# A change to a kernel

A Trainium2 kernel in raw Bass. Each change is traced through the code before it is run; then its result is given, and at the end why.

## The inputs

From the reference program:

~~~python
D_MODEL = 1024
BATCH = 1
SEQ = 1024
DEPTH = 1
DEC_BATCH = 8
DEC_SEQ = 4
PAST_LEN = 8192
PAGE_SIZE = 128
HEAD_DIM = 64
N_HEADS = 8
D_ATTN = N_HEADS * HEAD_DIM
D_CONV = D_MODEL - D_ATTN
CONV_WIDTH = 3
WINDOWS = (128, 512, 2048)
DILATIONS = (1, 4, 16)
MAX_WINDOW = max(WINDOWS)
Q_BLOCK = 128
D_IN = 3 * D_ATTN + 3 * D_CONV
D_FF = -(-8 * D_MODEL // (3 * 256)) * 256
RMS_EPS = 1e-6
ATTN_SCALE = HEAD_DIM ** -0.5
NEG_INF = -1e30
kernel_name = "hymba_longnet_shortconv_step"
_drawn_inputs = setup_inputs
def setup_inputs(seed: int = 0) -> dict:
    key = jax.random.key(seed)
    ks = jax.random.split(key, 16)
    f32 = jnp.float32
    n_buf = min(MAX_WINDOW, PAST_LEN)
    def nrm(k, shape, scale):
        return jax.random.normal(k, shape, f32) * scale
    return {
        'x_prompt': nrm(ks[0], (BATCH, SEQ, D_MODEL), 1.0),
        'x_sample': nrm(ks[1], (DEC_BATCH, DEC_SEQ, D_MODEL), 1.0),
        'state_attn_k': nrm(ks[2], (DEPTH, DEC_BATCH, n_buf, N_HEADS, HEAD_DIM), 1.0),
        'state_attn_v': nrm(ks[3], (DEPTH, DEC_BATCH, n_buf, N_HEADS, HEAD_DIM), 1.0),
        'state_conv': nrm(ks[4], (DEPTH, DEC_BATCH, CONV_WIDTH - 1, D_CONV), 1.0),
        'norm_mix_g': 1.0 + nrm(ks[5], (DEPTH, D_MODEL), 0.01),
        'w_in': nrm(ks[6], (DEPTH, D_MODEL, D_IN), D_MODEL ** -0.5),
        'w_conv': nrm(ks[7], (DEPTH, CONV_WIDTH, D_CONV), CONV_WIDTH ** -0.5),
        'w_out': nrm(ks[8], (DEPTH, D_ATTN + D_CONV, D_MODEL), (D_ATTN + D_CONV) ** -0.5),
        'norm_ffn_g': 1.0 + nrm(ks[9], (DEPTH, D_MODEL), 0.01),
        'w_gate': nrm(ks[10], (DEPTH, D_MODEL, D_FF), D_MODEL ** -0.5),
        'w_up': nrm(ks[11], (DEPTH, D_MODEL, D_FF), D_MODEL ** -0.5),
        'w_down': nrm(ks[12], (DEPTH, D_FF, D_MODEL), D_FF ** -0.5),
        'norm_final_g': 1.0 + nrm(ks[13], (D_MODEL,), 0.01),
    }
def setup_inputs(seed=0):
    import zlib
    import numpy as np
    out = dict(_drawn_inputs(seed))
    spreads = {}
    factors = {'norm_mix_g': 3.827,
     'norm_ffn_g': 39.864,
     'norm_final_g': 30.028,
     'state_attn_k': 2.942,
     'state_attn_v': 3.572}
    for name, (base, spread) in spreads.items():
        noise = np.random.default_rng([zlib.crc32(name.encode()), seed]).standard_normal(out[name].shape)
        drawn = base * np.exp(spread * noise) if base else spread * noise
        out[name] = __import__('jax').numpy.asarray(drawn.astype(out[name].dtype))
    for name, factor in factors.items():
        out[name] = (out[name] * factor).astype(out[name].dtype)
    return out
~~~

## The kernel

This version passes the check below. Parts that the changes do not touch are left out, as marked.

~~~python
from contextlib import ExitStack
import numpy as np
import concourse.bass as bass
from concourse import mybir
F32 = mybir.dt.float32
F32R = mybir.dt.float32r
I32 = mybir.dt.int32
I16 = mybir.dt.int16
ALU = mybir.AluOpType
ACT = mybir.ActivationFunctionType
AX = mybir.AxisListType
P = 128
# ... lines 13 to 15 left out
NB, NT = 8, 4
SAMP = NB * NT
TOK = PROMPT + SAMP
NC = 3
CH = TOK // NC
HEADS, HD = 8, 64
# ... lines 22 to 33 left out
HALF = ROW // 2
# ... lines 35 to 39 left out
RING = 3
# ... lines 41 to 46 left out
def f32(ap):
    return ap.bitcast(F32)
def build(nc, xT, w, gains, taps, conv_state, state_k, state_v, yT, kT, v_out, conv_tail):
    with ExitStack() as ctx:
        def sb(name, shape, dt=F32):
            return ctx.enter_context(nc.sbuf_tensor(name, shape, dt))
        def sem(name):
            return ctx.enter_context(nc.semaphore(name))
        with nc.sbuf_tensor("late", [P, 2, KT, TOK], F32) as late:
            pass
        act_hi = sb("act_hi", [P, KT, TOK], F32R)
        act_lo = sb("act_lo", [P, KT, TOK], F32R)
# ... lines 59 to 68 left out
        s_turn = sb("s_turn", [P, 8, P])
        work = sb("work", [P, 4244])
        age_i = sb("age_i", [P, 1024], I16)
        ident = sb("ident", [P, P])
        ones = sb("ones", [P, P])
# ... lines 74 to 78 left out
        row_neg, row_sum, row_rec = (sb(n, [P, 8]) for n in ("row_neg", "row_sum", "row_rec"))
        k_s = sb("k_s", [P, 4, SAMP])
        v_s = sb("v_s", [SAMP, DA])
        q_blk = sb("q_blk", [P, 4, NB, NT * HEADS])
# ... lines 83 to 88 left out
        head_mask = sb("head_mask", [P, HEADS, HD])
# ... lines 90 to 112 left out
        o_b = resid[:, 0:512]
        stack = [resid[:, 5376:8448], late[:, 1, 4:8, :].rearrange("p k t -> p (k t)")[:, 0:3072]]
        st_q = [s[:, 0:1024] for s in stack]
        st_k = [s[:, 1024:2048] for s in stack]
        st_v = [s[:, 2048:3072].rearrange("p (k e) -> p k e", k=KT) for s in stack]
# ... lines 118 to 123 stand in the diff
            if i == 0:
                return out32[:, :, :].rearrange("p a t -> p (a t)")[:, 1024 + P * h:1024 + P * h + P]
            if i == 1:
                return s_turn[:, 2 * h:2 * h + 2, :].rearrange("p a t -> p (a t)")
            base, room = ((3840, 768), (0, 896), (1792, 1024))[(i - 2) % 3]
            return resid[:, base + room * h:base + room * h + n]
        ps = ctx.enter_context(nc.psum_tensor("ps", [P, 8, 512], F32))
        q_d = nc.dram_tensor("q_d", [4, P, TOK], F32).ap()
        consts_in = sem("consts_in")
        x_in = [sem(f"x_in{k}") for k in range(KT)]
        w_in = [sem(f"w_in{i}") for i in range(STAGE)]
        rows_stored = [sem(f"rows_stored{i}") for i in range(OUT_RING)]
        k_ld, v_ld = [sem("k_ld0"), sem("k_ld1")], [sem("v_ld0"), sem("v_ld1")]
        qk_in, v_in = [sem("qk_in0"), sem("qk_in1")], [sem("v_in0"), sem("v_in1")]
        x2_in = [sem(f"x2_in{k}") for k in range(KT)]
        y_out = sem("y_out")
        made = sem("made")
# ... lines 141 to 156 stand in the diff
        kept, own_put = sem("kept"), sem("own_put")
        c_used, b_used, tail_done = sem("c_used"), sem("b_used"), sem("tail_done")
# ... lines 159 to 165 stand in the diff
        def norm_slot(which, i):
            return sq6[i % 6] if which == 0 else out32[:, 2 + i % 2, :]
        def cols(c):
            return slice(CH * c, CH * (c + 1))
        def fill_tiles(f):
            t, h, k0, nk = FILLS[f]
            return (p_turn[h][t // 2 % 2][:, k0:k0 + nk, P * (t % 2):P * (t % 2) + P],
                    ps[:, 4 + f % 3, 0:P * nk].rearrange("p (k t) -> p k t", k=nk))
        @block.sync
        def _(sp):
            def unit(u, slot=None):
                if slot is not None or u >= STAGE:
                    sp.wait_ge(w_split, 2 * (u - STAGE) + 2)
                s = u % STAGE if slot is None else slot
                sp.dma_start(w_stage[:, s, :], w[u]).then_inc(w_in[s], 16)
            unit(0)
            sp.dma_start(g_sb[:, :, :], gains).then_inc(consts_in, 16)
            sp.dma_start(taps_sb[:, :, :], taps).then_inc(consts_in, 16)
            sp.dma_start(cst_sb[:, :, :, :], conv_state).then_inc(consts_in, 16)
            for k in range(KT):
                sp.dma_start(res[:, k, :], xT[:, k, :]).then_inc(x_in[k], 16)
            for u in range(1, 4):
                unit(u)
            def load_keys(m):
                b, hp = divmod(m, 4)
                if m >= 2:
                    sp.wait_ge(s_scored, m - 1)
                sp.dma_start(k_ring[m % 2][:, :, SAMP * (1 - b):SAMP * (1 - b) + KEYS],
                             state_k[hp, :, 4 * b:4 * b + 4, :]).then_inc(k_ld[m % 2], 16)
            def load_values(n):
                b, i = divmod(n, KBLK)
                if n >= 2:
                    sp.wait_ge(s_pv, n - 1)
                sp.dma_start(v_ring[n % 2], state_v[i, :, 4 * b:4 * b + 4, :]).then_inc(v_ld[n % 2], 16)
            for u in range(QK_UNITS):
                for j in range(NC * u, NC * u + NC):
                    n, c = QK_ORDER[j]
                    sp.wait_ge(job_copied, j + 1)
                    sp.dma_start((q_d[n] if n < 4 else kT[n - 4])[:, cols(c)],
                                 out32[:, j % OUT_RING, :]).then_inc(rows_stored[j % OUT_RING], 16)
                unit(u + 4)
                if u in FIRST_KEYS_BEHIND:
                    sp.wait_ge(y_done, NC * KT)
                    load_keys(FIRST_KEYS_BEHIND.index(u))
            for i in range(V_JOBS):
                j, vb, tt = QK_JOBS + i, i // VT, i % VT
                m = P if tt < VT - 1 else SAMP
                sp.wait_ge(job_copied, j + 1)
                sp.dma_start(v_out[tt * P:tt * P + m, 256 * vb:256 * vb + 256],
# ... lines 215 to 219 left out
                if i in SCORES_BEHIND:
                    load_keys(SCORES_BEHIND.index(i) + 2)
            unit(15)
            sp.wait_ge(job_done, QK_JOBS + V_JOBS)
# ... lines 224 to 248 left out
            def load_queries_keys(g):
                sp.dma_start(st_q[g % 2], q_d[g, :, 0:PROMPT]).then_inc(qk_in[g % 2], 16)
                sp.dma_start(st_k[g % 2], kT[g, :, 0:PROMPT]).then_inc(qk_in[g % 2], 16)
            def load_pair_values(g):
                sp.dma_start(st_v[g % 2], v_out[0:PROMPT, P * g:P * g + P].rearrange("(k p) n -> p k n", p=P)
                             ).then_inc(v_in[g % 2], 16)
            for s in range(OUT_RING):
                sp.wait_ge(rows_stored[s], 16 * ROWS_STORED[s])
            sp.wait_ge(s_scored, 8)
            sp.wait_ge(s_biased, 2)
# ... lines 259 to 261 left out
            sp.wait_ge(job_done, IN_JOBS)
            load_queries_keys(1)
            load_pair_values(1)
            for g in (2, 3):
                unit(25 + g)
                sp.wait_ge(scored, KT * (g - 1))
                load_queries_keys(g)
                sp.wait_ge(pv_done, 4 * (g - 1))
                load_pair_values(g)
            sp.wait_ge(turned, fills_through(STEPS - 1))
            for k in range(KT):
                sp.dma_start(res[:, k, :], xT[:, k, :]).then_inc(x2_in[k], 16)
            for u in range(OUT0 + 3 + STAGE, 37):
                unit(u)
            with sp.Fori(0, 10) as it:
                for s in range(6):
                    unit(6 * it + 37 + s, (37 + s) % STAGE)
            unit(97)
            for i in range(NC * KT):
                c, k = divmod(i, KT)
                sp.wait_ge(y_done, 2 * NC * KT + i + 1)
                sp.dma_start(yT[:, k, cols(c)], res[:, k, cols(c)]).then_inc(y_out, 16)
            sp.wait_ge(tail_done, 4)
            sp.dma_start(conv_tail, tail_sb[:, :, :]).then_inc(y_out, 16)
            sp.wait_ge(y_out, 16 * (NC * KT + 1))
        @block.gpsimd
        def _(pool):
            chain = Chain(pool, pool_chain)
            chain(pool.memset(ident[:, :], 0.0))
            pool.memset(ones[:, :], 1.0).then_inc(made, 1)
            chain(pool.affine_select(out=ident[:, :], in_=ident[:, :], compare_op=ALU.not_equal, fill=1.0,
                                     base=0, pattern=[[-1, P]], channel_multiplier=1))
            def split(u, slot, stage, arrived, released, hi=None, lo=None):
                pool.wait_ge(w_in[stage], arrived)
                if released is not None:
                    pool.wait_ge(job_done, released)
                    pool.tensor_tensor(gate_cell[:, 0:1], ones[:, 0:1], ones[:, 0:1], ALU.mult)
# ... lines 299 to 301 left out
                pool.tensor_tensor(lo, w_stage[:, stage, :], f32(hi), ALU.subtract).then_inc(w_split, 1)
# ... lines 303 to 310 left out
            pool.iota(head_i, pattern=[[1, HEADS], [0, HD]], base=0, channel_multiplier=0)
# ... lines 312 to 315 left out
            pool.memset(q_blk[:, :, :, :], 0.0).then_inc(q_zeroed, 1)
            straight(1)
            straight(2)
            for i in range(1, NC * KT, 2):
                c, k = divmod(i, KT)
                pool.wait_ge(hi_done, i + 1)
                pool.tensor_tensor(act_lo[:, k, cols(c)], norm_slot(0, i), f32(act_hi[:, k, cols(c)]),
                                   ALU.subtract).then_inc(pool_lo, 1)
            def conv_low(p):
                pool.wait_ge(conv_hi, p + 1)
                pool.tensor_tensor(pair_lo[:, p, :], acc_c, f32(pair_hi[:, p, :]), ALU.subtract).then_inc(conv_lo, 1)
            for u in range(3, OUT0 + 1):
# ... lines 328 to 347 stand in the diff
                    return
                for i in range(NC * half, NC * half + NC):
                    f, c = divmod(i, NC)
                    pool.wait_ge(hid_hi, 12 * it + 6 * g + i + 1)
                    pool.tensor_tensor(pair_lo[:, 2 * (g % 2) + f, cols(c)], silu[:, f, cols(c)],
                                       f32(pair_hi[:, 2 * (g % 2) + f, cols(c)]), ALU.subtract).then_inc(hid_lo, 1)
            pool.wait_ge(pv_done, STEPS // 2)
# ... lines 355 to 366 left out
            for j, (n, c) in enumerate(LAST_ORDER):
                pool.wait_ge(h_sq, NC * KT + j + 1)
                if n == 0:
                    pool.tensor_copy(ssum[:, cols(c)], sq6[j % 6]).then_inc(last_ss, 1)
                else:
                    pool.wait_ge(last_ss, j)
                    pool.tensor_tensor(ssum[:, cols(c)], ssum[:, cols(c)], sq6[j % 6], ALU.add).then_inc(last_ss, 1)
        @block.tensor
        def _(pe):
# ... lines 376 to 382 left out
            def tile_job(bank, c, slot):
                for k in range(KT):
                    mm = three_pass(ps[:, bank, 0:CH], slot, k, slice(P * k, P * k + P),
                                    act_hi[:, k, cols(c)], act_lo[:, k, cols(c)], k == 0, k == KT - 1)
                mm.then_inc(job_done, 1)
            pe.wait_ge(made, 1)
            for k in range(KT):
                pe.wait_ge(sq_done, k + 1)
                for c in range(NC):
                    mm = pe.matmul(ps[:, c, 0:CH], ones[:, :], sq[k % 2][:, cols(c)], start=(k == 0), stop=(k == KT - 1))
                mm.then_inc(ss_done, 1)
# ... lines 394 to 402 left out
            def sample_scores(m):
# ... lines 404 to 409 left out
                for half in range(2):
                    for j in range(4):
                        mm = pe.matmul(ps[32 * j:32 * j + 32, half, 0:HALF], q_blk[:, hp, 4 * b + j, :],
                                       k_ring[m % 2][:, j, HALF * half:HALF * half + HALF], start=(hp == 0), stop=(hp == 3))
                mm.then_inc(s_scored, 1)
            def sample_turn(b):
                first, own = SAMP * (1 - b), KEYS * b
                pe.wait_ge(s_exped, b + 1)
                for i in range(KBLK):
                    mm = pe.transpose(ps[:, i // 4, P * (i % 4):P * (i % 4) + P],
                                      s_row[:, first + P * i:first + P * i + P], ident[:, :])
                pe.transpose(ps[0:SAMP, 1, 384:512], s_row[:, own:own + SAMP], ident[:, :]).then_inc(s_turned, 1)
            def sample_own_values(b):
# ... lines 423 to 426 left out
                for j in range(4):
                    pe.matmul(ps[32 * j:32 * j + 32, 2, :], s_turn[0:SAMP, 7, 32 * j:32 * j + 32], v_s[:, :],
                              start=True, stop=False)
            def sample_values(n):
                b, i = divmod(n, KBLK)
                pe.wait_ge(v_ld[n % 2], 16 * (n // 2 + 1))
                for j in range(4):
                    mm = pe.matmul(ps[32 * j:32 * j + 32, 2, :], s_turn[:, i, 32 * j:32 * j + 32], v_ring[n % 2][:, j, :],
                                   start=False, stop=(i == KBLK - 1))
                mm.then_inc(s_pv, 1)
            def sample_channels(b):
                pe.wait_ge(s_weighed, b + 1)
                for n in range(4):
                    mm = pe.matmul(ps[:, 2, 16 * n:16 * n + 16], o_b[:, P * n:P * n + P], sel_t[:, :],
                                   start=True, stop=True)
                mm.then_inc(s_chan, 1)
            for i in range(V_JOBS):
                j, vb, tt = QK_JOBS + i, i // VT, i % VT
                m = P if tt < VT - 1 else SAMP
                tk = slice(P * tt, P * tt + m)
# ... lines 447 to 449 left out
                for k in range(KT):
                    u = QK_UNITS + 2 * vb + k // 4
                    hi, lo = (last_hi, last_lo) if u == CONV0 - 1 else (w_hi[:, u % RING], w_lo[:, u % RING])
                    wc = slice(256 * (k % 4), 256 * (k % 4) + 256)
                    out = ps[0:m, IN_BANK + i % 6, 0:256]
                    pe.matmul(out, act_hi[:, k, tk], hi[:, wc], start=(k == 0), stop=False)
                    pe.matmul(out, act_hi[:, k, tk], lo[:, wc], start=False, stop=False)
                    mm = pe.matmul(out, act_lo[:, k, tk], hi[:, wc], start=False, stop=(k == KT - 1))
                mm.then_inc(job_done, 1)
                if i in SCORES_BEHIND:
                    sample_scores(SCORES_BEHIND.index(i))
            def scores(t):
# ... lines 462 to 472 left out
                for half in range(1 if n <= 512 else 2):
                    width = min(n - 512 * half, 512)
                    for h in range(2):
                        r = slice(HD * h, HD * h + HD)
                        mm = pe.matmul(ps[:, 2 * h + half, 0:width], st_q[g % 2][r, P * i:P * i + P],
                                       st_k[g % 2][r, 512 * half:512 * half + width], start=True, stop=True)
                mm.then_inc(scored, 1)
            def turn(t):
                for f in range(fills_through(t - 1), fills_through(t)):
                    h, k0, nk = FILLS[f][1:]
# ... lines 483 to 489 stand in the diff
                    mm.then_inc(turned, 1)
            def values(u, part):
                g, i = u // 4, 2 * (u % 4) + 1
                half = (i + 1) // 2
                if part == 0:
                    pe.wait_ge(v_in[g % 2], 16 * (g // 2 + 1))
                    pe.wait_ge(act_copied, copied_through(2 * u + 1, 0))
# ... lines 497 to 503 stand in the diff
                        r = slice(HD * h, HD * h + HD)
                        mm = pe.matmul(ps[r, 7, qs], st_v[g % 2][:, k, r], p_turn[h][u % 2][:, k, qs],
                                       start=(k == 0), stop=(k == i))
                if part:
                    mm.then_inc(pv_done, 1)
            def out_job(j):
                n, c = OUT_ORDER[j]
                unit_ready(OUT0 + n)
                if j < 2:
                    pe.wait_ge(biased, 2 * STEPS)
                if j >= 6:
                    pe.wait_ge(h_done, j - 5)
                if j == 2:
                    pe.wait_ge(act_copied, copied_through(STEPS - 1, 0))
                    pe.wait_ge(dve_copied, copied_through(STEPS - 1, 1))
                for i, k in enumerate((4, 5, 6, 7, 0, 1, 2, 3)):
                    hi, lo = (act_hi, act_lo) if k < 4 else (pair_hi, pair_lo)
                    if k == 3 and n == 0:
                        pe.wait_ge(mix_lo, STEPS // 2 - 2 + c)
                    mm = three_pass(ps[:, j % 6, 0:CH], (OUT0 + n) % RING, k, slice(P * k, P * k + P),
                                    hi[:, k % 4, cols(c)], lo[:, k % 4, cols(c)], i == 0, i == KT - 1)
                mm.then_inc(job_done, 1)
            def conv_bank_free(cj):
                if cj < 0:
                    pe.wait_ge(job_copied, QK_JOBS + 12 + conv_bank(cj) - IN_BANK + 1)
                    return
                p, r = divmod(cj, 9)
                pe.wait_ge((h_copied, c_used, b_used)[r // NC], NC * p + r % NC + 1)
            for cj in range(CONV_JOBS):
                n, c = divmod(cj, NC)
                if c == 0:
                    unit_ready(CONV0 + n)
                conv_bank_free(cj - CONV_RING)
                tile_job(conv_bank(cj), c, n % RING)
                if cj == 1:
                    sample_turn(0)
                if cj == 3:
                    pe.wait_ge(job_copied, QK_JOBS + V_JOBS)
                    sample_own_values(0)
                if cj in VALUES_BEHIND:
                    sample_values(VALUES_BEHIND.index(cj))
                for m in range(4):
                    if cj == LATE_SCORES_BEHIND[m]:
                        sample_scores(4 + m)
                if cj == 16:
                    sample_channels(0)
                if cj == 17:
                    sample_turn(1)
                if cj == 19:
                    sample_own_values(1)
                if cj in LATE_VALUES_BEHIND:
# ... lines 555 to 563 stand in the diff
            pe.wait_ge(b_used, 12)
            for t in range(2, STEPS):
                scores(t)
                turn(t - 2)
                if t >= 4:
                    values((t - 4) // 2, t % 2)
            pe.wait_ge(conv_lo, 4)
            pe.wait_ge(s_mixed, 2)
            turn(STEPS - 2)
            values(STEPS // 2 - 2, 0)
            out_job(0)
            turn(STEPS - 1)
            values(STEPS // 2 - 2, 1)
            out_job(1)
            values(STEPS // 2 - 1, 0)
            values(STEPS // 2 - 1, 1)
            def sum_of_squares(which, c):
                pe.wait_ge((h_ss, last_ss)[which], chunk_end(which, c))
                if which == 0 and c == 2:
                    pe.wait_ge(mean_sq, NC + 1)
                bank = 6 + c % 2 if which == 0 else c
                pe.matmul(ps[:, bank, 0:CH], ones[:, :], ssum[:, cols(c)], start=True, stop=True).then_inc(ss_all, 1)
            for j in range(2, NC * KT):
                out_job(j)
                if j in SUMS_BEHIND:
                    sum_of_squares(0, SUMS_BEHIND.index(j))
            def gate_up(it, g, first=False):
# ... lines 591 to 598 left out
                for n in range(2 if first else 0, 4):
                    u = FFN0 + n if first else FFN0 + 6 * g - 2 + n
                    unit_ready(12 * it + u)
                    for c in range(NC):
                        if n >= 2:
                            i = FIRST_GATES.index((n - 2, c)) if first else 3 * (n - 2) + c
# ... lines 605 to 608 left out
            def down(it, g, last=False):
# ... lines 610 to 616 left out
                for i in range(NC * KT):
# ... lines 618 to 623 left out
                    for f in range(2):
                        hi, lo = (last_hi, last_lo) if last and f else (w_hi[:, (u0 + f) % RING], w_lo[:, (u0 + f) % RING])
                        hi, lo = hi[:, P * n:P * n + P], lo[:, P * n:P * n + P]
                        out = ps[:, 6 + i % 2, 0:CH]
# ... lines 628 to 630 left out
                        mm = pe.matmul(out, lo, x_hi, start=False, stop=(f == 1))
                    mm.then_inc(job_done, 1)
                    if last and i in LAST_SUMS_BEHIND:
                        sum_of_squares(1, LAST_SUMS_BEHIND.index(i))
# ... lines 635 to 643 left out
        def _(act):
            def copy(out, in_):
                return act.activation(out, in_, ACT.Copy)
# ... lines 647 to 649 left out
            def normal_hi(which, c):
                for k in range(KT):
                    i = KT * c + k
                    act.wait_ge(y_done, NC * KT * which + i + 1)
                    copy(act_hi[:, k, cols(c)], norm_slot(which, i)).then_inc(hi_done, 1)
# ... lines 655 to 663 left out
            for j in range(QK_JOBS + V_JOBS):
# ... lines 665 to 669 left out
                if j < QK_JOBS:
                    copy(out32[:, j % OUT_RING, :], ps[:, IN_BANK + j % 6, 0:CH]).then_inc(job_copied, 1)
                else:
# ... lines 673 to 675 left out
                    if tt == VT - 1:
                        copy(v_s[:, 256 * vb:256 * vb + 256], ps[0:m, IN_BANK + i % 6, 0:256]).then_inc(v_kept, 1)
                    copy(out32[0:m, j % OUT_RING, 0:256], ps[0:m, IN_BANK + i % 6, 0:256]).then_inc(job_copied, 1)
# ... lines 679 to 682 left out
            def sample_turned(b):
# ... lines 684 to 686 left out
                copy(s_turn[:, 0:4, :], ps[:, 0, :].rearrange("p (i r) -> p i r", i=4)).then_inc(s_copied, 1)
                copy(s_turn[:, 4:7, :], ps[:, 1, 0:384].rearrange("p (i r) -> p i r", i=3)).then_inc(s_copied, 1)
                copy(s_turn[0:SAMP, 7, :], ps[0:SAMP, 1, 384:512]).then_inc(s_copied, 1)
            def conv_gates(p):
# ... lines 691 to 694 left out
                for c in range(NC):
                    cj = 9 * p + c
                    act.wait_ge(job_done, QK_JOBS + V_JOBS + cj + 1)
                    copy(h_c[:, cols(c)], ps[:, conv_bank(cj), 0:CH]).then_inc(h_copied, 1)
            def conv_high(p):
                act.wait_ge(b_used, NC * p + NC)
                copy(pair_hi[:, p, :], acc_c).then_inc(conv_hi, 1)
# ... lines 702 to 712 left out
            def exponential(t, h):
                x = 2 * (t % 4) + h
                act.wait_ge(biased, 2 * t + h + 1)
                act.activation(prow(t, h), prow(t, h), ACT.Exp, scale=-1.0, bias=row_neg[:, x:x + 1],
                               accum_out=row_sum[:, x:x + 1]).then_inc(exped, 1)
            def turned_copies(t, h):
                for f in range(fills_through(t - 1), fills_through(t)):
                    if copies(f)[0] == 0 and FILLS[f][1] == h:
                        act.wait_ge(turned, f + 1)
                        if t >= 4:
                            act.wait_ge(pv_done, t // 2 - 1)
# ... lines 724 to 742 stand in the diff
                act.wait_ge(h_done, NC * KT * which + j + 1)
                if j >= 6:
                    act.wait_ge((h_ss, last_ss)[which], j - 5)
                act.activation(sq6[j % 6], res[:, n, cols(c)], ACT.Square).then_inc(h_sq, 1)
            for j in range(NC * KT):
                square(0, j)
                if j in SUMS_BEHIND:
                    take_root(1, SUMS_BEHIND.index(j))
                    normal_hi(1, SUMS_BEHIND.index(j))
            take_root(1, 2)
            normal_hi(1, 2)
            def gates(it, g, first=False):
                job = OUT_JOB0 + 24 if first else 72 * it + FFN_JOB0 + 36 * g
                for i in range(6):
# ... lines 757 to 760 left out
                    act.activation(silu[:, f, cols(c)], ps[:, 3 * f + c, 0:CH], ACT.Silu).then_inc(silu_done, 1)
                for i in range(6):
# ... lines 763 to 766 left out
                    copy(pair_hi[:, 2 * (g % 2) + f, cols(c)], silu[:, f, cols(c)]).then_inc(hid_hi, 1)
# ... lines 768 to 771 left out
            for j in range(NC * KT):
                square(1, j)
                if j - 1 in LAST_SUMS_BEHIND:
                    take_root(2, LAST_SUMS_BEHIND.index(j - 1))
            take_root(2, 2)
        @block.vector
        def _(dve):
            chain = Chain(dve, dve_chain)
            def count_steps(out, age, age_n, n_i, a, b, scale):
                yield chain(dve.tensor_scalar(n_i, age_n, 3, None, ALU.bitwise_and))
                yield chain(dve.tensor_scalar(b, n_i, 0.0, None, ALU.is_equal))
                yield chain(dve.scalar_tensor_tensor(a, age, 512.0, b, ALU.is_le, ALU.mult))
# ... lines 784 to 786 left out
                yield chain(dve.scalar_tensor_tensor(b, age, 2048.0, b, ALU.is_le, ALU.mult))
                yield chain(dve.tensor_tensor(a, a, b, ALU.add))
                yield chain(dve.scalar_tensor_tensor(a, age, 0.0, a, ALU.is_ge, ALU.mult))
                yield chain(dve.tensor_scalar(b, a, 0.0, MASKED * scale, ALU.is_equal, ALU.mult))
                yield chain(dve.tensor_scalar(out, a, 2.0, LN2 * scale, ALU.is_equal, ALU.mult))
                yield chain(dve.tensor_tensor(out, out, b, ALU.add))
                yield chain(dve.tensor_scalar(b, a, 3.0, LN3 * scale, ALU.is_equal, ALU.mult))
                yield chain(dve.tensor_tensor(out, out, b, ALU.add))
            def row_constants():
# ... lines 796 to 799 left out
                chain(dve.tensor_scalar(slope_i[:, :], row_f[:, 3:4], -2.0 ** 23, 129 * 2.0 ** 23, ALU.mult, ALU.add))
                chain(dve.tensor_scalar(slope_n[:, :], slope_i[:, :].bitcast(F32), -1.0, None, ALU.mult))
                chain(dve.tensor_scalar(head_mask[:, :, :], head_i, row_f[:, 3:4], None, ALU.is_equal))
                chain(dve.tensor_scalar(sel_t[:, :], col_i[:, :], row_f[:, 1:2], None, ALU.is_equal))
            def key_steps():
                token, turn = row_f[:, 1:2], row_f[:, 2:3]
                own = key_age.rearrange("p (n k) -> p n k", k=SAMP)[:, 0:30:29, :]
                ok = key_a.rearrange("p (n k) -> p n k", k=SAMP)[:, 0:30:29, :]
                yield chain(dve.tensor_scalar(key_age[:, SAMP:SAMP + KEYS], key_i[:, :], turn, None, ALU.add))
                yield chain(dve.tensor_scalar(own, own_i[:, :, :], token, None, ALU.add))
                yield chain(dve.tensor_scalar(ok, own, turn, None, ALU.is_le))
                yield chain(dve.scalar_tensor_tensor(own, own, 1.0, ok, ALU.add, ALU.mult))
                yield chain(dve.tensor_scalar(own, own, 1.0, None, ALU.subtract))
                yield chain(dve.tensor_copy(key_t, key_age))
                yield from count_steps(key_bias, key_age, key_t, key_n, key_a, key_b, 8.0)
                yield chain(dve.scalar_tensor_tensor(key_bias, key_age, slope_n[:, 0:1], key_bias, ALU.mult, ALU.add))
# ... lines 816 to 819 left out
            def mean_square(which, c):
# ... lines 821 to 825 left out
                dve.tensor_scalar(rstd[:, cols(c)], ps[:, bank, 0:CH], 1.0 / D, EPS, ALU.mult, ALU.add).then_inc(mean_sq, 1)
            def normal(which, c, k, dst):
# ... lines 828 to 830 left out
                dve.scalar_tensor_tensor(dst, res[:, k, cols(c)], g_sb[:, which, k:k + 1], rstd[:, cols(c)],
                                         ALU.mult, ALU.mult).then_inc(y_done, 1)
            def norm(which, c):
                def low(i):
# ... lines 835 to 838 left out
                    dve.tensor_tensor(act_lo[:, k, cols(c)], norm_slot(which, i), f32(act_hi[:, k, cols(c)]),
                                      ALU.subtract).then_inc(lo_done, 1)
# ... lines 841 to 859 left out
            def put_own(m):
                b, hp = divmod(m, 4)
                if m >= 2:
                    dve.wait_ge(s_scored, m - 1)
                dve.tensor_copy(k_ring[m % 2][:, :, KEYS * b:KEYS * b + SAMP],
                                k_s[:, hp, :].unsqueeze(1).broadcast_to([P, 4, SAMP])).then_inc(own_put, 1)
            for j in range(QK_JOBS + V_JOBS):
                dve.wait_ge(job_copied, j + 1)
                src = out32[:, j % OUT_RING, :]
                if j < QK_JOBS and QK_ORDER[j][1] == NC - 1:
# ... lines 870 to 872 left out
                    if n < 4:
                        for hh in range(2):
                            r = slice(HD * hh, HD * hh + HD)
                            dve.tensor_copy(q_blk[r, n, :, :].rearrange("p b (t h) -> p b t h", t=NT)[:, :, :, 2 * n + hh],
# ... lines 877 to 884 left out
                if j - QK_JOBS in SCORES_BEHIND:
                    put_own(SCORES_BEHIND.index(j - QK_JOBS) + 2)
# ... lines 887 to 889 left out
            def sample_biased(b):
                dve.wait_ge(s_scored, 4 * b + 4)
# ... lines 892 to 896 left out
                dve.tensor_tensor_reduce(
                    s_row.rearrange("p (a n) -> p a n", a=2), ps[:, 0:2, 0:HALF],
                    key_bias[:, SAMP * b:SAMP * b + ROW].rearrange("p (a n) -> p a n", a=2), -HD ** -0.5, 3e38,
                    ALU.add, ALU.min, s_neg[:, b:b + 1]).then_inc(s_biased, 1)
            def sample_weighed(b):
                dve.wait_ge(s_pv, KBLK * (b + 1))
                dve.wait_ge(s_scored, 8)
                chain(dve.reciprocal(s_rec[:, b:b + 1], s_sum[:, b:b + 1]))
                dve.scalar_tensor_tensor(o_b, ps[:, 2, :], s_rec[:, b:b + 1],
                                         head_mask[:, :, :].rearrange("p h d -> p (h d)"), ALU.mult,
                                         ALU.mult).then_inc(s_weighed, 1)
            def sample_kept(b):
                dve.wait_ge(s_chan, b + 1)
                dve.tensor_copy(o_s[:, :, 16 * b:16 * b + 16],
                                ps[:, 2, 0:64].rearrange("p (n t) -> p n t", n=4)).then_inc(s_kept, 1)
            def conv_gated(p):
                for c in range(NC):
                    cj = 9 * p + NC + c
                    dve.wait_ge(job_done, QK_JOBS + V_JOBS + cj + 1)
                    dve.wait_ge(h_copied, NC * p + c + 1)
                    gate = ps[:, conv_bank(cj), 0:CH]
                    if c < NC - 1:
                        dve.tensor_tensor(u_c[:, 2 + CH * c:2 + CH * c + CH], gate, h_c[:, cols(c)],
                                          ALU.mult).then_inc(c_used, 1)
                    else:
                        n = CH - SAMP
                        chain(dve.tensor_tensor(u_c[:, 2 + CH * c:2 + PROMPT], gate[:, 0:n], h_c[:, CH * c:PROMPT], ALU.mult))
                        dve.tensor_tensor(u_s[:, :, 2:6], gate[:, n:CH].rearrange("p (b t) -> p b t", b=NB),
                                          h_c[:, PROMPT:].rearrange("p (b t) -> p b t", b=NB),
                                          ALU.mult).then_inc(c_used, 1)
                chain(dve.tensor_copy(u_s[:, :, 0:2], cst_sb[:, p, :, :]))
                dve.wait_ge(c_used, NC * p + NC)
            def conv_taps(p):
# ... lines 930 to 932 left out
                for k in range(3):
                    w_k = taps_sb[:, p, k:k + 1]
                    for acc, u in ((acc_c[:, 0:PROMPT], u_c[:, k:k + PROMPT]), (acc_s, u_s[:, :, k:k + NT])):
                        if k == 0:
                            chain(dve.tensor_scalar(acc, u, w_k, None, ALU.mult))
                        else:
                            chain(dve.scalar_tensor_tensor(acc, u, w_k, acc, ALU.mult, ALU.add))
# ... lines 940 to 942 left out
            def conv_out(p, c):
                cj = 9 * p + 2 * NC + c
                dve.wait_ge(job_done, QK_JOBS + V_JOBS + cj + 1)
                dve.tensor_tensor(acc_c[:, cols(c)], ps[:, conv_bank(cj), 0:CH], acc_c[:, cols(c)],
                                  ALU.mult).then_inc(b_used, 1)
            def head_bias(g, h):
                chain(dve.scalar_tensor_tensor(bias_h[h][g % 2], age_i[:, :], -8.0 * SLOPE[2 * g + h], count8,
                                               ALU.mult, ALU.add))
            def biased_scores(t, h):
                i, x = t % KT, 2 * (t % 4) + h
                n = P * (i + 1)
                dve.tensor_tensor_reduce(
                    prow(t, h), ps[:, 2 * h:2 * h + 2, :].rearrange("p a b -> p (a b)")[:, 0:n],
                    bias_h[h][t // KT % 2][:, 896 - P * i:1024], -HD ** -0.5, 3e38, ALU.add, ALU.min,
                    row_neg[:, x:x + 1]).then_inc(biased, 1)
            def reciprocals(t):
                x = 2 * (t % 4)
                dve.wait_ge(exped, 2 * t + 2)
                dve.reciprocal(row_rec[:, x:x + 2], row_sum[:, x:x + 2]).then_inc(rec_done, 1)
            def turned_copies(t):
                for f in range(fills_through(t - 1), fills_through(t)):
                    if copies(f)[0] == 1:
                        dve.wait_ge(turned, f + 1)
# ... lines 966 to 976 stand in the diff
                    if last_use(t) is not None:
                        dve.wait_ge(turned, fills_through(last_use(t)))
                    biased_scores(t, 0)
                if 1 <= t <= STEPS:
                    reciprocals(t - 1)
# ... lines 982 to 988 stand in the diff
                    if t == 3:
                        dve.wait_ge(conv_lo, 4)
                    head_bias(t // KT + 1, t % KT - 3)
            sample_biased(0)
            conv_gated(0)
# ... lines 994 to 1003 left out
            sample_kept(0)
# ... lines 1005 to 1007 left out
            conv_gated(2)
            conv_taps(2)
            conv_out(2, 0)
            conv_out(2, 1)
# ... lines 1012 to 1021 stand in the diff
            step(1)
            conv_out(3, 2)
            dve.wait_ge(job_done, IN_JOBS)
            dve.wait_ge(s_kept, 2)
            dve.tensor_copy(act_hi[:, 0:4, PROMPT:TOK], o_s[:, :, :]).then_inc(s_mixed, 1)
            dve.wait_ge(s_mixed, 1)
            dve.tensor_tensor(act_lo[:, 0:4, PROMPT:TOK], o_s[:, :, :], f32(act_hi[:, 0:4, PROMPT:TOK]),
# ... lines 1029 to 1036 stand in the diff
                if which == 0:
                    dve.wait_ge(x2_in[n], 16)
                bank = j % 6 if which == 0 else 6 + j % 2
                dve.tensor_tensor(res[:, n, cols(c)], ps[:, bank, 0:CH], res[:, n, cols(c)],
                                  ALU.add).then_inc(h_done, 1)
            def add_squares(j):
# ... lines 1043 to 1046 left out
                else:
                    dve.wait_ge(h_ss, OUT_ORDER.index((n - 1, c)) + 1)
                    dve.tensor_tensor(ssum[:, cols(c)], ssum[:, cols(c)], sq6[j % 6], ALU.add).then_inc(h_ss, 1)
            for j in range(NC * KT):
# ... lines 1051 to 1053 left out
                if j in SUMS_BEHIND:
                    mean_square(1, SUMS_BEHIND.index(j))
                    norm(1, SUMS_BEHIND.index(j))
# ... lines 1057 to 1059 left out
            def hidden_of(it, g, first=False):
                job = OUT_JOB0 + 24 + 6 if first else 72 * it + FFN_JOB0 + 36 * g + 6
                for i in range(6):
                    f, c = divmod(i, NC)
                    dve.wait_ge(job_done, job + i + 1)
                    dve.wait_ge(silu_done, 12 * it + 6 * g + (FIRST_GATES.index((f, c)) if first else i) + 1)
                    dve.tensor_tensor(silu[:, f, cols(c)], ps[:, 3 * f + c, 0:CH], silu[:, f, cols(c)],
                                      ALU.mult).then_inc(hidden, 1)
            hidden_of(0, 0, first=True)
            with dve.Fori(0, 5) as it:
                for g in (1, 2):
                    hidden_of(it, g)
                    for i in range(NC * KT):
                        n, c = divmod(i, NC)
                        dve.wait_ge(job_done, 72 * it + FFN_JOB0 + 36 * g + 12 + i + 1)
                        dve.tensor_tensor(res[:, n, cols(c)], ps[:, 6 + i % 2, 0:CH], res[:, n, cols(c)],
                                          ALU.add).then_inc(added, 1)
            tiles = []
            for j in range(NC * KT):
# ... lines 1079 to 1081 left out
                if j - 1 in LAST_SUMS_BEHIND:
                    c = LAST_SUMS_BEHIND.index(j - 1)
# ... lines 1084 to 1090 left out
class Chain:
    def __init__(self, eng, sem):
        self.eng, self.sem, self.base, self.n = eng, sem, 0, 0
    def __call__(self, ins):
        ins.then_inc(self.sem, 1)
        self.n += 1
        self.eng.wait_ge(self.sem, self.base + self.n)
# ... lines 1098 to 1112 left out
STEPS = 4 * KT
# ... lines 1114 to 1126 left out
def jobs_through(u):
    if u < QK_UNITS:
        return QK_ORDER.index((u, NC - 1)) + 1
# ... lines 1130 to 1133 left out
    if u < FFN0:
        return IN_JOBS + OUT_ORDER.index((u - OUT0, NC - 1)) + 1
    if u < FFN0 + 2:
        return IN_JOBS + len(OUT_ORDER) + FIRST_GATES.index((u - FFN0, NC - 1)) + 1
# ... lines 1138 to 1147 left out
def conv_bank(cj):
    return 3 + cj % CONV_RING
def kept_through(j):
    return sum((2 if n < 4 else 1) for n, c in QK_ORDER[:j + 1] if c == NC - 1)
ROWS_STORED = [len(range(s, QK_JOBS + V_JOBS, OUT_RING)) for s in range(OUT_RING)]
def fills():
    out = []
    for t in range(STEPS):
        i = t % KT
        out += [(t, h, 0, min(i + 1, 4)) for h in range(2)]
        if i >= 4:
            out += [(t, h, 4, i - 3) for h in range(2)]
    return out
FILLS = fills()
def fills_through(t):
    return sum(1 for f in FILLS if f[0] <= t)
def copies(f):
    by = 1 if FILLS[f][2] else 0
    return by, sum(1 for g in FILLS[:f + 1] if (1 if g[2] else 0) == by)
def copied_through(t, by):
    return sum(1 for f in FILLS if f[0] <= t and (1 if f[2] else 0) == by)
# ... lines 1169 to 1195 left out
def kernel(x_prompt, x_sample, state_attn_k, state_attn_v, state_conv, norm_mix_g, w_in, w_conv, w_out,
# ... lines 1197 to 1220 left out
    k = k.transpose(2, 0, 1).reshape(TOK, HEADS, HD)
    v = v.reshape(TOK, HEADS, HD)
    tail = tail.transpose(2, 1, 0).reshape(18, D - DA)
    return (a(y[:PROMPT])[None], a(y[PROMPT:]).reshape(NB, NT, D),
            a(k[:PROMPT])[None, None], a(v[:PROMPT])[None, None], a(tail[:2])[None, None],
            a(k[PROMPT:]).reshape(1, NB, NT, HEADS, HD), a(v[PROMPT:]).reshape(1, NB, NT, HEADS, HD),
            a(tail[2:]).reshape(1, NB, 2, D - DA))
~~~

## The check

Each version is built for the chip and then run in the instruction-level simulator with its race detector on. The run must end, and the outputs must be finite and agree with the reference within bounds. A version can fail by a data race, a semaphore race, a deadlock, NaN or inf, wrong values, a read of memory that it has not written, or a refusal by the build. The simulator fills memory that was never written with NaN and refuses most reads of bytes that still belong to an earlier tile.

## Change 1, to the kernel above

~~~diff
--- before.py
+++ after.py
@@ -118,6 +118,8 @@
         late_p = late[:, 0, 4:8, :].rearrange("p k t -> p (k t)")
         p_turn = [[v_buf[:, b, :].rearrange("p (k t) -> p k t", k=KT) for b in range(2)],
                   [late_p[:, 2048 * b:2048 * b + 2048].rearrange("p (k t) -> p k t", k=KT) for b in range(2)]]
+        recip = [[q_blk[:, t, 4 * h:4 * h + 4, :].rearrange("p b x -> p (b x)") for h in range(2)] for t in range(4)]
+        o_mixed = [s_turn[:, 4 + 2 * b:6 + 2 * b, :].rearrange("p a t -> p (a t)") for b in range(2)]
         def prow(t, h):
             i = t % KT
             n = P * (i + 1)
@@ -141,16 +143,17 @@
         w_split = sem("w_split")
         pool_chain = sem("pool_chain")
         pool_lo = sem("pool_lo")
-        normed, last_ss = sem("normed"), sem("last_ss")
+        spread, last_ss = sem("spread"), sem("last_ss")
         conv_lo, q_zeroed = sem("conv_lo"), sem("q_zeroed")
         ss_done, ss_all = sem("ss_done"), sem("ss_all")
         job_done = sem("job_done")
         s_scored, s_turned, s_pv, s_chan = sem("s_scored"), sem("s_turned"), sem("s_pv"), sem("s_chan")
-        scored, turned, pv_done = sem("scored"), sem("turned"), sem("pv_done")
+        scored, turned, pv_done, rec_spread = sem("scored"), sem("turned"), sem("pv_done"), sem("rec_spread")
         sq_done, root, hi_done = sem("sq_done"), sem("root"), sem("hi_done")
         job_copied, h_copied, conv_hi = sem("job_copied"), sem("h_copied"), sem("conv_hi")
         s_exped, s_copied = sem("s_exped"), sem("s_copied")
         exped, act_copied, mix_hi, v_kept = sem("exped"), sem("act_copied"), sem("mix_hi"), sem("v_kept")
+        rec_copied = sem("rec_copied")
         h_sq, silu_done, hid_hi = sem("h_sq"), sem("silu_done"), sem("hid_hi")
         dve_chain = sem("dve_chain")
         mean_sq, y_done, lo_done = sem("mean_sq"), sem("y_done"), sem("lo_done")
@@ -159,7 +162,7 @@
         tables_done = sem("tables_done")
         s_biased, s_weighed, s_kept, s_mixed = sem("s_biased"), sem("s_weighed"), sem("s_kept"), sem("s_mixed")
         biased, rec_done = sem("biased"), sem("rec_done")
-        dve_copied, mix_lo = sem("dve_copied"), sem("mix_lo")
+        dve_copied, mixed, mix_lo = sem("dve_copied"), sem("mixed"), sem("mix_lo")
         h_done, h_ss = sem("h_done"), sem("h_ss")
         hidden, hid_lo, added = sem("hidden"), sem("hid_lo"), sem("added")
         block = ctx.enter_context(nc.Block())
@@ -328,20 +331,33 @@
                 straight(u)
                 if u >= CONV0 + 5 and (u - CONV0 - 5) % 3 == 0:
                     conv_low((u - CONV0 - 5) // 3)
-            def normalise(t):
+            def spread_reciprocals(t):
                 pool.wait_ge(rec_done, t + 1)
+                if t == 0:
+                    pool.wait_ge(s_scored, 8)
+                if t >= 4:
+                    pool.wait_ge(rec_spread, (t - 4) // 2 + 1)
                 for h in range(2):
                     x = 2 * (t % 4) + h
-                    pool.tensor_scalar(prow(t, h), prow(t, h), row_rec[:, x:x + 1], None, ALU.mult).then_inc(normed, 1)
-            normalise(0)
-            normalise(1)
+                    pool.tensor_scalar(recip[t % 4][h], ident[:, :], row_rec[:, x:x + 1], None, ALU.mult).then_inc(spread, 1)
+            def mixed_low(u):
+                g, q = u // 4, 256 * (u % 4)
+                pool.wait_ge(mix_hi, u + 1)
+                pool.tensor_tensor(act_lo[:, g, q:q + 256], o_mixed[u % 2], f32(act_hi[:, g, q:q + 256]),
+                                   ALU.subtract).then_inc(mix_lo, 1)
+            spread_reciprocals(0)
+            spread_reciprocals(1)
             conv_low(3)
             for t in range(2, STEPS):
-                normalise(t)
+                spread_reciprocals(t)
+                if t % 2 == 0 and t >= 6:
+                    mixed_low((t - 6) // 2)
                 if t == KT:
                     straight(OUT0 + 1)
                 if t == 2 * KT:
                     straight(OUT0 + 2)
+            for u in range(STEPS // 2 - 3, STEPS // 2):
+                mixed_low(u)
             def hidden_low(it, u):
                 g, half = lows_behind(u)
                 if g is None:
@@ -483,7 +499,7 @@
                     if f >= 3:
                         copied, n = copies(f - 3)
                         pe.wait_ge((act_copied, dve_copied)[copied], n)
-                    pe.wait_ge(normed, 2 * t + h + 1)
+                    pe.wait_ge(exped, 2 * t + h + 1)
                     for k in range(nk):
                         mm = pe.transpose(ps[:, 4 + f % 3, P * k:P * k + P],
                                           prow(t, h)[:, P * (k0 + k):P * (k0 + k) + P], ident[:, :])
@@ -497,7 +513,13 @@
                     if copied_through(2 * u + 1, 1):
                         pe.wait_ge(dve_copied, copied_through(2 * u + 1, 1))
                     if u:
-                        pe.wait_ge(mix_lo, u)
+                        pe.wait_ge(mixed, u)
+                    pe.wait_ge(spread, 4 * u + 4)
+                    for x in range(4):
+                        r = slice(HD * (x % 2), HD * (x % 2) + HD)
+                        mm = pe.matmul(ps[r, 7, 256 + P * (x // 2):384 + P * (x // 2)], ones[:, r],
+                                       recip[(2 * u + x // 2) % 4][x % 2], start=True, stop=True)
+                    mm.then_inc(rec_spread, 1)
                 for k in range(half * part, half * part + half):
                     qs = slice(P, 256) if k == i else slice(0, 256)
                     for h in range(2):
@@ -555,9 +577,9 @@
                     sample_values(KBLK + LATE_VALUES_BEHIND.index(cj))
                 if cj == 31:
                     sample_channels(1)
-                if cj == 32:
+                if cj == 33:
                     scores(0)
-                if cj == 33:
+                if cj == 34:
                     scores(1)
             pe.wait_ge(h_copied, 12)
             pe.wait_ge(c_used, 12)
@@ -724,19 +746,27 @@
                         copy(*fill_tiles(f)).then_inc(act_copied, 1)
             def mixed_high(u):
                 g, q = u // 4, 256 * (u % 4)
-                act.wait_ge(pv_done, u + 1)
-                copy(act_hi[:, g, q:q + 256], ps[:, 7, 0:256]).then_inc(mix_hi, 1)
+                act.wait_ge(mixed, u + 1)
+                copy(act_hi[:, g, q:q + 256], o_mixed[u % 2]).then_inc(mix_hi, 1)
+            def reciprocals_copy(u):
+                act.wait_ge(rec_spread, u + 1)
+                if u >= 2:
+                    act.wait_ge(mix_lo, u - 1)
+                copy(o_mixed[u % 2], ps[:, 7, 256:512]).then_inc(rec_copied, 1)
             for t in range(STEPS + 2):
-                if t % 2 == 0 and t >= 6:
-                    mixed_high((t - 6) // 2)
+                if t % 2 == 1 and t >= 5:
+                    reciprocals_copy((t - 5) // 2)
                 for h in range(2):
                     if t >= 2:
                         turned_copies(t - 2, h)
                     if t < STEPS:
                         exponential(t, h)
+                if t % 2 == 0 and t >= 6:
+                    mixed_high((t - 6) // 2)
                 if t == 1:
                     conv_high(3)
             mixed_high(STEPS // 2 - 2)
+            reciprocals_copy(STEPS // 2 - 1)
             mixed_high(STEPS // 2 - 1)
             def square(which, j):
                 n, c = H_ORDERS[which][j]
@@ -966,11 +996,10 @@
                         if t >= 4:
                             dve.wait_ge(pv_done, t // 2 - 1)
                         dve.tensor_copy(*fill_tiles(f)).then_inc(dve_copied, 1)
-            def mixed_low(u):
-                g, q = u // 4, 256 * (u % 4)
-                dve.wait_ge(mix_hi, u + 1)
-                dve.tensor_tensor(act_lo[:, g, q:q + 256], ps[:, 7, 0:256], f32(act_hi[:, g, q:q + 256]),
-                                  ALU.subtract).then_inc(mix_lo, 1)
+            def mixed_out(u):
+                dve.wait_ge(pv_done, u + 1)
+                dve.wait_ge(rec_copied, u + 1)
+                dve.tensor_tensor(o_mixed[u % 2], ps[:, 7, 0:256], o_mixed[u % 2], ALU.mult).then_inc(mixed, 1)
             def step(t):
                 if t < STEPS:
                     dve.wait_ge(scored, t + 1)
@@ -982,7 +1011,7 @@
                 if t < STEPS:
                     biased_scores(t, 1)
                 if t % 2 == 0 and t >= 6:
-                    mixed_low((t - 6) // 2)
+                    mixed_out((t - 6) // 2)
                 if t >= 2:
                     turned_copies(t - 2)
                 if t < STEPS - KT and t % KT in (3, 4):
@@ -1012,10 +1041,10 @@
             conv_out(2, 2)
             sample_weighed(1)
             conv_gated(3)
+            sample_kept(1)
             conv_taps(3)
             head_bias(0, 0)
             head_bias(0, 1)
-            sample_kept(1)
             conv_out(3, 0)
             step(0)
             conv_out(3, 1)
@@ -1029,8 +1058,8 @@
                               ALU.subtract).then_inc(s_mixed, 1)
             for t in range(2, STEPS + 2):
                 step(t)
-            mixed_low(STEPS // 2 - 2)
-            mixed_low(STEPS // 2 - 1)
+            mixed_out(STEPS // 2 - 2)
+            mixed_out(STEPS // 2 - 1)
             def add_product(which, j):
                 n, c = H_ORDERS[which][j]
                 dve.wait_ge(job_done, (OUT_JOB0, LAST_JOB0)[which] + j + 1)
~~~

### Trace

1. Hunks in order.
 - `recip` views `q_blk` as 4 slots × 2 heads × 128 columns. `o_mixed` views `s_turn[:, 4:8]` as two 256-column buffers.
 - Semaphores: `normed` leaves; `spread`, `rec_spread`, `rec_copied` and `mixed` come in.
 - Pool: `normalise` becomes `spread_reciprocals`, and `mixed_low` moves here from Vector.
 - PE `turn` waits on `exped`. PE `values` gains four matmuls into `ps[:, 7, 256:512]`. `scores(0)` and `scores(1)` move to cj 33 and 34.
 - ACT: `mixed_high` reads `o_mixed`, and `reciprocals_copy` reads `ps[:, 7, 256:512]`.
 - DVE: `mixed_out` replaces `mixed_low`. `sample_kept(1)` moves ahead of `conv_taps(3)`.

2. `recip` bytes. `q_blk` is `[P, 4, 8, 32]`, so `[:, t, 4*h:4*h+4, :]` gives 4 × 32 = 128 columns, matching `ident`. The old readers are the eight `sample_scores`; Pool waits `s_scored, 8` at t == 0, which orders its first overwrite. For reuse, t=4 waits `rec_spread` 1, which follows PE's reads of slots 0 and 1; t=6 waits 2; t=31 waits 27//2+1 = 14, and `values(13)` read slots 26%4=2 and 27%4=3. Correct for t=31, slot 3.

3. `o_mixed` bytes. `prow` with i == 1 takes `s_turn[:, 0:4]`, and `o_mixed` takes 4:8, so they are disjoint. The old readers are `sample_values` and `sample_own_values` on PE, earlier than `rec_spread` in PE order, and the Trainium skill states that matmuls complete in program order. ACT's first write waits for `rec_spread` 1. Reuse at u=2 waits `mix_lo` 1, which is Pool's last read of buffer 0; at u=15 it waits 14, meaning `mixed_low(13)` is done. Both are covered.

4. Arithmetic. `ones[:, r]` against `ident * row_rec` sums each column to the reciprocal of that query, on 64 partitions. x%2 selects the head rows and x//2 the even or odd query tile, as in the `values` columns 0:128 and 128:256. Unnormalised exponentials are at most about 1, because the bias is the row extreme. Scaling after the value product gives the same result.

5. Does the overwriting of `row_rec` lose its order now that PE's turn does not wait for Pool? `reciprocals(2u+4)` runs in `step(2u+5)`, after `scored` reaches 2u+6. PE issues `scores(2u+5)` after `values(u, 0)`, which waited `spread, 4 * u + 4`. So Pool has read slots 2u and 2u+1 first.

6. `act_lo` readers: PE dropped its wait on `mix_lo` in `values`. `out_job(0)` reads k = 0, 1, 2 before the wait at k == 3. It follows `values(14, 0)`, which waits `mixed` 14; `mixed_out(13)` waits `rec_copied` 14; `reciprocals_copy(13)` waits `mix_lo` 12, which covers u = 0..11, all of g = 0..2. The k = 3 waits of 14, 15 and 16 cover u = 12..15. This stays ordered.

7. Deadlock, first trips. `step(1)` gives `rec_done` 1 and `step(2)` gives 2, so `spread` reaches 4. PE at t=4 runs `values(0, 0)`, giving `rec_spread` 1. ACT at t=5 copies; PE at t=5 gives `pv_done` 1; DVE `step(6)` gives `mixed` 1; ACT at t=6 gives `mix_hi` 1, and Pool at t=6 gives `mix_lo` 1. PE at t=6 needs `mixed` 1 and `spread` 8, both reachable.
 Middle, u=7: PE at t=18 needs `mixed` 7 from `step(18)`, which needs `scores(18)`, issued before it, and `rec_copied` 7 from ACT at t=17, which needs `mix_lo` 5 from Pool at t=14.
 Last: `values(15, 0)` needs `mixed` 15 from the tail `mixed_out(14)`, fed by `reciprocals_copy(14)` at ACT t=33. That copy needs `mix_lo` 13 from Pool at t=30, before the 13..15 tail. No cycle.

8. Moved scores. `scores(0)` uses banks 0 and 2. `sample_kept(1)` needs `s_chan` 2, issued at cj 31, while `conv_gated(3)` before it needs jobs 30..32, so it can run. `conv_out(3, 0)` needs job 33 and `conv_out(3, 1)` job 34, both issued before `scores(1)`; `step(1)` comes before `conv_out(3, 2)`. No cycle among the printed waits. Lines 462 to 472, the head of `scores`, are left out.

9. Bank 7 under three engines. In `values(u, 0)` PE waits `mixed, u`, writes columns 256:512 and increments `rec_spread`. With no further wait it starts `ps[r, 7, qs]` for k = 0 .. half-1. ACT is released by exactly that increment: `act.wait_ge(rec_spread, u + 1)`, then `copy(o_mixed[u % 2], ps[:, 7, 256:512])`.
 Does PE's `start=True` spoil the reciprocals? It clears bits over the bank, not data, and nothing accumulates onto 256:512 afterwards. The values are safe.
 Does anything keep PE's writes off the bank during ACT's read? `rec_copied` is waited on only by DVE in `mixed_out`. PE's next related wait is `mixed, u + 1`, in the next `values(…, 0)`. For u=0 PE writes k=0 (half = 1) on partitions 0-63 and 64-127, while ACT reads all 128 partitions of the same bank. For u=3, half = 4 gives eight matmuls, and part 1 follows too.
 The Trainium skill's PSUM page says a TensorE write and a ScalarE read of one bank × quadrant collide even at disjoint columns, raise an error and can give the reader wrong data. Disjoint bytes therefore do not close this.

10. The other bank 7 accesses. DVE's `mixed_out(u)` waits `pv_done, u + 1` and `rec_copied, u + 1`, so PE has finished and ACT has finished; PE returns only after `mixed`. The removed code chained PE, ACT and DVE through `pv_done`, `mix_hi` and `mix_lo`, so no two engines met in the bank. The new ACT read is the one pair left open.

11. New operands are legal. Pool touches only SBUF (`q_blk`, `ident`, `row_rec`, `o_mixed`, `act_hi`, `act_lo`), and `mixed_out` has one PSUM input. Each new semaphore has one incrementing engine.

12. Weighing. Buffers, counts and values close. The unordered pair in bank 7, PE's value matmuls against `reciprocals_copy`, is present from u=0 and for every u, since ACT is released just as PE goes on writing. The forecast is a data race of the PSUM bank kind. The remaining doubt is whether the detector flags disjoint columns of one bank; if it does not, the change would pass.

Verdict before the run: it fails with a data race (chance of passing: 27 in 100).

### Result

The version failed with a data race.

~~~text
PsumBankConflict: PSUM bank conflict (core 0): Activation READ(ps) and the earlier PE WRITE(ps) both use PSUM bank 7, partitions 0-31, and nothing orders them: the earlier instruction is PE instruction #2077 and engine Activation is only synchronized with PE instructions through #2076.
Prior Instruction I-3547 :  PE Matmult out=[dt.float32@ps_set+3584:[[4096, 64], [1, 256]]] in=[dt.float32@v_buf_set:[[4096, 128], [1, 256]], dt.float32@resid_set+7424:[[8448, 128], [1, 64]]] start_tensor_calc=True stop_tensor_calc=False tile_size=(128, 64) tile_position=(0, 0) 
Current Instruction I-10573 : ACT Activation wait:S[rec_spread]>=1 out=[dt.float32@s_turn_set+512:[[1024, 128], [1, 256]]] in=[dt.float32@ps_set+3840:[[4096, 128], [1, 256]], 0, 1, 0] func=ActivationFunctionType.Copy  update:S[rec_copied]++1
~~~

## Trying a fix

Step 9 found this. PE #2077, writing from `ps_set+3584`, is the first value matmul; ACT's read of `ps_set+3840` is `reciprocals_copy(0)`, released by `rec_spread` 1 at #2076. PE must wait for `rec_copied`, `u + 1`, before its value matmuls, in every `values(u, 0)`.

~~~diff
--- before.py
+++ after.py
@@ -521,4 +521,5 @@
                                        recip[(2 * u + x // 2) % 4][x % 2], start=True, stop=True)
                     mm.then_inc(rec_spread, 1)
+                    pe.wait_ge(rec_copied, u + 1)
                 for k in range(half * part, half * part + half):
                     qs = slice(P, 256) if k == i else slice(0, 256)
~~~

The wait keeps PE off bank 7 until ACT has read it. The new risk is a cycle. `reciprocals_copy(u)` stands first in ACT step 2u+5; before it ACT needs `scores(2u+4)` and `turn(2u+2)`, both issued before `values(u, 0)`. It needs `mix_lo` u-1 from Pool step 2u+2. For u=14 and 15 the tails also close. Left-out waits or a hidden later fault remain possible. Chance of passing: 88 in 100.

The patched version passed the check.

The patched version passes: the wait cures the fault and none of the feared cycles appeared. It was not run on a chip. "PE must wait" is too strong: ACT could wait for `pv_done`, `u + 1`, with `reciprocals_copy` moved behind that step's `turned_copies`. Moving the reciprocals to another bank would need an ordering of its own, since `scores` uses banks 0 to 3 and `turn` uses banks 4 to 6. PE gives up overlapping part 0 of `values` with ACT's copy. The wait for `rec_copied` in `mixed_out` is now implied by `pv_done`.

## Why change 1 failed

Before the change, ACT read bank 7 only after `pv_done`, and PE returned to it only after `mix_lo`.

The deciding rule is from the Trainium skill's PSUM page: two engines must not use one bank × quadrant at once, even at disjoint columns. The page reports `PSUM_COLLISION` and mostly wrong reader data for measured overlaps, so a chip run in which the two overlap would be harmed; not run.

The trace in hindsight. The forecast was right, and step 9 decided it: "Disjoint bytes therefore do not close this". Recounts agree: `rec_spread` 14 at t = 31, `mix_lo` 14 at u = 15, `mix_lo` 5 behind `mixed` 7, and eight matmuls in part 0 at u = 3.

Step 12's doubt, whether the detector flags disjoint columns of one bank, is settled: it does. Step 6's cover for k == 3 needs each chunk's n == 0 job to come ahead of that chunk's other jobs in the unprinted `OUT_ORDER`. Step 8 leaves the head of `scores` open and says so. The patched version passed with both as they stood, so no second fault showed.

To carry over. When a change puts a second result into the unused columns of a PSUM bank, check that the engine reading it is ordered against every other engine's accesses to the same bank and quadrant, the producer's next writes included, not only against the write it consumes.
